# A change to a kernel

A Trainium2 kernel in Tile. Each change is traced through the code before it is run; then its result is given, and at the end why.

## The inputs

From the reference program:

~~~python
D_MODEL = 2048
BATCH = 1
SEQ = 256
DEPTH = 2
DEC_BATCH = 8
DEC_SEQ = 4
PAST_LEN = 2048
PAGE_SIZE = 128
N_MIX_LAYERS = (DEPTH + 1) // 2
N_SSM_LAYERS = DEPTH // 2
GLA_HEADS = 4
GLA_DK = D_MODEL // 16
GLA_DV = D_MODEL // 8
GLA_RANK = 16
GLA_LOGIT_NORM = 16.0
RET_HEADS = 4
RET_DK = D_MODEL // 16
RET_DV = D_MODEL // 8
GLA_KEY = GLA_HEADS * GLA_DK
GLA_VAL = GLA_HEADS * GLA_DV
RET_KEY = RET_HEADS * RET_DK
RET_VAL = RET_HEADS * RET_DV
D_MIX = GLA_VAL + RET_VAL
IN_COLS = 2 * GLA_KEY + 2 * GLA_VAL + GLA_RANK + 2 * RET_KEY + 2 * RET_VAL
CHUNK = 16
ROPE_BASE = 10000.0
S5_GROUP = 16
S5_GROUPS = D_MODEL // S5_GROUP
S5_STATE = 64
D_FF = 4 * D_MODEL
EPS = 1e-6
kernel_name = "hybrid_gla_retnet_s5_adaln_step"
~~~

The reference program's inputs, by name, type and shape:

~~~text
x_prompt: float32 [1, 256, 2048]
x_sample: float32 [8, 4, 2048]
state_gla: float32 [1, 8, 4, 128, 256]
state_ret: float32 [1, 8, 4, 128, 256]
state_s5_re: float32 [1, 8, 128, 64]
state_s5_im: float32 [1, 8, 128, 64]
c_prompt: float32 [1, 2048]
c_sample: float32 [8, 2048]
w_ada: float32 [2, 2, 2048, 6144]
b_ada: float32 [2, 2, 6144]
norm_pre: float32 [2, 2, 2048]
norm_post: float32 [2, 2, 2048]
w_in_mix: float32 [1, 2048, 6160]
w_gla_gk: float32 [1, 16, 512]
b_gla_gk: float32 [1, 512]
gla_head_norm: float32 [1, 4, 256]
ret_head_norm: float32 [1, 4, 256]
w_out_mix: float32 [1, 2048, 2048]
s5_lam_re: float32 [1, 128, 64]
s5_lam_im: float32 [1, 128, 64]
s5_log_dt: float32 [1, 128]
s5_b_re: float32 [1, 128, 64, 16]
s5_b_im: float32 [1, 128, 64, 16]
s5_c_re: float32 [1, 128, 16, 64]
s5_c_im: float32 [1, 128, 16, 64]
s5_d: float32 [1, 2048]
w_glu_a: float32 [1, 2048, 2048]
w_glu_b: float32 [1, 2048, 2048]
w_mlp_up: float32 [2, 2048, 8192]
w_mlp_down: float32 [2, 8192, 2048]
~~~

## The kernel

This version passes the check below. Parts that the changes do not touch are left out, as marked.

~~~python
import math
from contextlib import ExitStack
import numpy as np
import concourse.bass as bass
import concourse.tile as tile
from concourse import mybir
F32 = mybir.dt.float32
F32R = mybir.dt.float32r
I32 = mybir.dt.int32
AF = mybir.ActivationFunctionType
OP = mybir.AluOpType
AX = mybir.AxisListType
# ... lines 13 to 15 left out
NB, TS = 8, 4
NT = NP + NB * TS
# ... lines 18 to 31 left out
S_BM, S_GLA, S_RET, S_KM, S_END, S_KO = 0, 256, 384, 512, 520, 528
def _tables():
# ... lines 34 to 61 left out
    t[C_SMASK, :, S_KM:S_KM + 8] = ((p % 32)[:, None] // TS == np.arange(NB)[None, :])
# ... lines 63 to 84 left out
def _prep(a):
    a = {k: np.asarray(v) for k, v in a.items()}
    o = {}
    x = np.concatenate([a["x_prompt"].reshape(NP, D), a["x_sample"].reshape(NB * TS, D)], axis=0)
# ... lines 89 to 118 left out
    o["s5s"] = np.stack([a[k][0].reshape(NB, NPAIR, 128).transpose(2, 1, 0) for k in ("state_s5_re", "state_s5_im")],
# ... lines 120 to 132 left out
_OUTS = {
# ... lines 134 to 136 left out
    "o_s5p": (128, 2, NPAIR), "o_s5s": (128, 2, NPAIR, NB),
}
def build(tc, nc, d):
    mm = nc.tensor.matmul
    V, A, G = nc.vector, nc.scalar, nc.gpsimd
    E_ = mybir.EngineType
    es = ExitStack()
    const = es.enter_context(tc.tile_pool(name="const", bufs=1))
    rawp = es.enter_context(tc.tile_pool(name="raw", bufs=3))
    wp = es.enter_context(tc.tile_pool(name="w", bufs=4))
    c2p = es.enter_context(tc.tile_pool(name="c2", bufs=53))
    sp = es.enter_context(tc.tile_pool(name="small", bufs=3))
    mmp = es.enter_context(tc.tile_pool(name="mmp", bufs=2, space=PSUM))
    bp = es.enter_context(tc.tile_pool(name="bp", bufs=4, space=PSUM))
    ees = ExitStack()
    ep = ees.enter_context(tc.tile_pool(name="early", bufs=1, side="right"))
    aes = ExitStack()
    ap = aes.enter_context(tc.tile_pool(name="attn", bufs=1, side="right"))
    uid = [0]
    def nm(s):
        uid[0] += 1
        return f"{s}{uid[0]}"
    def c2(name="c", dt=F32, shape=(128, 2, NT)):
        return c2p.tile(list(shape), dt, name=nm(name), tag="c2")
    def pair():
        return mmp.tile([128, 2, 512], F32, name=nm("mm"), tag="mm")
    def bank(shape=(128, 512)):
        return bp.tile(list(shape), F32, name=nm("b"), tag="b")
# ... lines 165 to 178 left out
    def mod(n, l, s):
        if (n, l, s) not in mods:
            mods[n, l, s] = sp.tile([128, 16, 9], F32, name=nm(f"mod{n}"), tag=f"mod{n}", bufs=3 if n == "G" else 2)
        return mods[n, l, s]
    def load(src):
        raw = rawp.tile([128, 4, 512], F32, name=nm("raw"), tag="raw")
        nc.sync.dma_start(raw, src)
        return raw
    def split_w(raw, n=2, lo=(None, None)):
        out = []
        for hf in range(n):
            r = raw[:, 2 * hf:2 * hf + 2]
            wh = wp.tile([128, 2, 512], F32R, name=nm("wh"), tag="wh")
            A.copy(wh, r)
            wl = wp.tile([128, 2, 512], F32R, name=nm("wl"), tag="wl")
            (lo[hf] or V).tensor_sub(wl, r, wh.bitcast(F32))
            out.append((wh, wl))
        return out
    def split_a(t):
        hi = c2("hi", F32R)
        A.copy(hi, t)
# ... lines 200 to 202 left out
    def gran_mm(ps, halves, pr, acts, first, last, part=None):
        nk = len(acts)
        for k4 in range(nk) if part is None else (2 * part, 2 * part + 1):
            n = halves[0][0].shape[1]
            wh, wl = halves[k4 // n]
            hi, lo = acts[k4]
            for c in range(2):
                cs = slice(128 * (2 * pr + c), 128 * (2 * pr + c) + 128)
                o = ps[:, c, :NT]
                mm(o, wh[:, k4 % n, cs], hi, start=first and k4 == 0, stop=False)
                mm(o, wh[:, k4 % n, cs], lo, start=False, stop=False)
                mm(o, wl[:, k4 % n, cs], hi, start=False, stop=last and k4 == nk - 1)
    def chunks(pairs):
        return [(hi[:, c, :], lo[:, c, :]) for hi, lo in pairs for c in range(2)]
    def ada_mm(ps, blocks, n, raw):
        slot, kg = divmod(n, 4)
        for k4 in range(4):
            mm(ps[32 * k4:32 * k4 + 32, :], cpad[:, 4 * kg + k4, 18 - 9 * slot:50 - 9 * slot],
               raw[k4] if isinstance(raw, list) else raw[:, k4, :],
               start=n == 0, stop=n == 4 * len(blocks) - 1, tile_position=(0, 32 * k4))
# ... lines 223 to 225 left out
    def ada_end(ps, blocks):
        ev = c2("adae", shape=(128, 512))
        A.copy(ev, ps)
# ... lines 229 to 233 left out
        red = ep.tile([128, 4, 32], F32, name=nm("adar"), tag="adar", bufs=1)
        V.tensor_reduce(red, pt.rearrange("p (c j m) -> p c m j", c=4, j=4), axis=AX.X, op=OP.add)
        for slot, blk in enumerate(blocks):
            ada_out(blk, red[:, :, 9 * slot:9 * slot + 9])
        yield
    def ada_out(blk, v):
# ... lines 240 to 244 left out
        sl = slice(4 * eb, 4 * eb + 4)
        if nb < 4:
            V.tensor_add(mod("B", l, s)[:, sl, :], v, b)
            return
        t = ep.tile([128, 4, 9], F32, name=nm("adat"), tag="adat", bufs=2)
        V.tensor_add(t, v, b)
        if nb < 8:
            w = vec[:, V_PRE + g0:V_PRE + g0 + 4][:, :, None].to_broadcast([128, 4, 9])
            V.scalar_tensor_tensor(mod("A", l, s)[:, sl, :], t, 1.0, w, op0=OP.add, op1=OP.mult)
        else:
            w = vec[:, V_POST + g0:V_POST + g0 + 4][:, :, None].to_broadcast([128, 4, 9])
            V.tensor_mul(mod("G", l, s)[:, sl, :], t, w)
    def ada_group(blocks):
        ps = bank()
        for n in range(4 * len(blocks)):
            raw = load(ada_src(blocks, n))
            ada_mm(ps, blocks, n, raw)
            if n < 4 * len(blocks) - 1:
                yield
        for _ in ada_end(ps, blocks):
            pass
        yield 0
    def quarters(n):
        while True:
            if n > 0:
                yield [c2("adaw", shape=(128, 512)) for _ in range(4)]
            else:
                yield rawp.tile([128, 4, 512], F32, name=nm("raw"), tag="raw")
            n -= 1
    def ada_stream(groups, raws, depth=0):
        cnt = [0]
        src = iter([ada_src(g, n) for g in groups for n in range(4 * len(g))])
        held = []
        def ahead():
            if depth and cnt[0] >= depth and held:
                return
            cnt[0] += 1
            s_ = next(src, None)
            if s_ is not None:
                raw = next(raws)
                if isinstance(raw, list):
                    for k4, t in enumerate(raw):
                        nc.sync.dma_start(t, s_[:, k4])
# ... lines 288 to 294 stand in the diff
        for k, g in enumerate(groups):
            ps = bank()
            for n in range(4 * len(g)):
                ada_mm(ps, g, n, held.pop(0))
                ahead()
                yield 1
                if next(tail, "end") == "end":
                    ended.add(k - 1)
            tail = ada_end(ps, g)
        for _ in tail:
            yield 0
        ended.add(len(groups) - 1)
    ended = set()
    def drain(gen, n=10 ** 9):
        for _ in range(n):
            if next(gen, "end") == "end":
                break
    def newton(r, v):
        t = sp.tile([128, NT], F32, name=nm("t"), tag="rs", bufs=3)
        V.scalar_tensor_tensor(t, r, -0.5, r, op0=OP.mult, op1=OP.mult)
        V.tensor_mul(t, t, v)
        V.scalar_tensor_tensor(r, t, 1.5, r, op0=OP.add, op1=OP.mult)
    msq = sp.tile([128, NT], F32, name="msq", tag="msq", bufs=1)
    class Stat:
        def __init__(self, n_add=6):
            self.n, self.k, self.m = n_add, 0, 0
            self.acc = self.ps = self.due = None
        def total(self, t, end):
            self.ps = self.ps or bank((128, NT))
            for c in range(2):
                mm(self.ps, ones, t[:, c, :], start=self.m == 0 and c == 0, stop=end and c == 1)
            self.m += 1
        def add(self, t):
            self.k += 1
            sq = c2("sq")
            A.activation(sq, t, AF.Square)
            if self.due is not None:
                self.total(self.due, False)
                self.due = None
            if self.k > self.n:
                self.put(sq)
                return
            if self.k == 1:
                self.acc = sq
            else:
                V.tensor_add(self.acc, self.acc, sq)
            if self.k == self.n:
                self.put(self.acc)
        def put(self, t):
            if self.n and self.k < 8:
                self.due = t
            else:
                self.total(t, self.k == 8)
        def rstd(self, keep=False):
            r = sp.tile([128, NT], F32, name=nm("r"), tag="rs", bufs=3)
            v = msq if keep else sp.tile([128, NT], F32, name=nm("v"), tag="rs", bufs=3)
# ... lines 351 to 358 left out
    def modc(m, p):
        return m[:, 2 * p:2 * p + 2, 1:9][:, :, :, None].to_broadcast([128, 2, NB, TS])
# ... lines 361 to 364 left out
    def h_mod(t, p, l, s, act=False):
        mA, mB = mod("A", l, s), mod("B", l, s)
        for c in range(2):
            ch = 2 * p + c
            if act and c <= act - 1:
                A.activation(t[:, c, :NP], t[:, c, :NP], AF.Identity, bias=mB[:, ch, 0:1], scale=mA[:, ch, 0:1])
            else:
                V.tensor_scalar(t[:, c, :NP], t[:, c, :NP], mA[:, ch, 0:1], mB[:, ch, 0:1], op0=OP.mult, op1=OP.add)
        V.tensor_mul(smp(t), smp(t), modc(mA, p))
        V.tensor_add(smp(t), smp(t), modc(mB, p))
    def make_h(p, r, l, s, act=False):
        t = h_norm(p, r)
# ... lines 377 to 387 stand in the diff
            self.w = [c2("gs", shape=(128, 16, 32)), c2("gx", shape=(128, 16, 32))]
            for w in self.w:
                G.memset(w, 0.0)
            G.memset(self.w[0][:, :, 0:1], 1.0)
            G.tensor_mul(self.w[0][:, :, 1:10], self.g, self.g)
            G.tensor_copy(self.w[1][:, :, 1:10], self.g)
        def add(self, p, t):
            if self.last:
                self.st.add(t)
            else:
# ... lines 398 to 424 stand in the diff
                    V.tensor_mul(part, self.ps, self.sel[:, :NT])
                    self.st.ps = bank((128, NT))
                    mm(self.st.ps, self.sel[:, NT:NT + 128], part, start=True, stop=True)
# ... lines 428 to 438 stand in the diff
                        V.tensor_mul(t, t, bc2(r1))
                        (V if p % 2 else G).tensor_add(x[p], x[p], t)
                    for p in (1, 0, 2, 3, 4, 5, 6, 7):
                        A.dma_start(d["o_x"][:, 2 * p:2 * p + 2, :], x[p])
                    return None
                a = sp.tile([128, NT], F32, name=nm("a"), tag="rs", bufs=3)
                V.tensor_mul(a, sums[:, 1, :NT], r1)
                V.scalar_tensor_tensor(a, sums[:, 0, :NT], 2.0, a, op0=OP.mult, op1=OP.add)
                V.tensor_mul(a, a, r1)
                V.scalar_tensor_tensor(msq, a, 1.0 / D, msq, op0=OP.mult, op1=OP.add)
                V.tensor_scalar(msq, msq, EPS, None, op0=OP.max)
# ... lines 450 to 455 stand in the diff
                V.tensor_add(x[p], x[p], t)
            return r, update
# ... lines 458 to 463 stand in the diff
            self.hv[kg] = split_w(self.raw.pop(kg))
        def split_far(self, kg):
            raw, out = self.raw.pop(kg), []
            for k in range(4):
                wh, wl = c2("wh", F32R, shape=(128, 1, 512)), c2("wl", F32R, shape=(128, 1, 512))
                A.copy(wh, raw[:, k:k + 1])
                V.tensor_sub(wl, raw[:, k:k + 1], wh.bitcast(F32))
                out.append((wh, wl))
            self.hv[kg] = out
        def before(self, n, far=7):
            if n in (far, far - 1):
                self.w(n - far + 3)
            elif n in (far - 2, far - 3):
                self.split_far(n - far + 5)
            elif n == 1:
                self.w(0)
# ... lines 480 to 487 stand in the diff
                if k < 8:
                    update(k)
                    hs[k] = h_norm(k, r)
                if 0 <= k - 1 < 8:
                    lo = c2("lo", F32R)
                    V.tensor_sub(lo, hs.pop(k - 1), his[k - 1].bitcast(F32))
                    acts.extend(chunks([(his.pop(k - 1), lo)]))
                if k < 8:
                    h_mod(hs[k], k, l, 1, act=2)
                    his[k] = c2("hi", F32R)
                    A.copy(his[k], hs[k])
            with tc.manual_schedule(engines={E_.PE, E_.DVE, E_.Activation, E_.Pool}):
# ... lines 500 to 505 stand in the diff
                        gran_mm(ps[pr], self.hv[kg], pr, acts[4 * kg:4 * kg + 4], kg == 0, kg == 3)
# ... lines 507 to 513 stand in the diff
            slots = []
            for u in range(1, 17):
                slots += [("up", u, n) for n in range(4) if u < 16] + [("dn", u - 1, n) for n in range(4)]
            due = [0.0]
            def fill_in(rate):
                due[0] += rate
                while due[0] > 0:
                    due[0] -= next(fill, None) or 1
            def w_load(i):
                if i < len(slots):
                    k, u, n = slots[i]
                    self.raw[i] = load(d["g_up"][l, u, n] if k == "up" else d["g_dn"][l, n, u])
            def w_split(i):
                if i < len(slots):
                    hv[i] = split_w(self.raw.pop(i))
            def hidden(u, ps):
                hid[u] = []
                for pr in range(2):
# ... lines 532 to 534 left out
                    hid[u].append(split_a(t))
            acts, ps = self.head(r, update, fill)
            with tc.manual_schedule(engines={E_.PE, E_.SP}):
# ... lines 538 to 541 left out
                for i, (k, u, n) in enumerate(slots):
                    w_load(i + 2)
                    if i == len(slots) - 6 and not last:
                        sub.weights()
                    w_split(i + 1)
                    if k == "up":
                        for pr in range(2):
                            if n == 0:
                                ps[pr] = pair()
                            gran_mm(ps[pr], hv[i], pr, acts[4 * n:4 * n + 4], n == 0, n == 3)
                            fill_in(0.28 if side else 0.3)
                        if n == 3:
                            hidden(u, ps)
                        if side:
                            drain(side, 1)
                    else:
                        if n == 0:
                            ops = chunks(hid.pop(u))
                        g = kgran_(hv[i], ops, acc, n, u == 0, sub.add if u == 15 else None)
                        for _ in range(2):
                            drain(g, 2)
                            fill_in(0.28 if side else 0.3)
                        if side and n < 3:
                            drain(side, 1)
                    del hv[i]
# ... lines 567 to 573 stand in the diff
        t = c2("x")
        nc.sync.dma_start(t, src[:, 2 * p:2 * p + 2, :])
        return t
    st = Stat(7)
    first = ada_group([(0, 0, 0), (0, 0, 4)])
    for n in range(8):
# ... lines 580 to 584 left out
        if n == 6:
            r = st.rstd(keep=True)
        drain(first, 1)
    drain(first)
    def kgran_(hv, acts, acc, u, first, done=None):
        for pr in range(2):
            ps = pair()
            gran_mm(ps, hv, pr, acts, True, True)
            yield
            pi = 2 * u + pr
            if first:
                acc[pi] = c2("acc")
                A.copy(acc[pi], ps[:, :, :NT])
# ... lines 598 to 605 left out
    def ada_raws():
        while True:
            yield rawp.tile([128, 4, 512], F32, name=nm("raw"), tag="raw")
            yield ap.tile([128, 4, 512], F32, name=nm("raw"), tag="raw2", bufs=1)
    groups = [[(0, 0, kb), (0, 0, 4 + kb)] for kb in (1, 2, 3)] + [[(0, 0, 8), (0, 0, 9)], [(0, 0, 10), (0, 0, 11)]]
    groups += [[(0, 1, 0), (0, 1, 4), (0, 1, 1)], [(0, 1, 5), (0, 1, 2), (0, 1, 6)], [(0, 1, 3), (0, 1, 7)]]
    cond = ada_stream(groups, ada_raws())
    GK, GQ, GV, GG, RQ, RK, RV, RG = 0, 2, 4, 8, 12, 14, 16, 20
    glr = ap.tile([128, NT], F32, name="glr", tag="glr", bufs=1)
# ... lines 615 to 619 left out
    at = c2
# ... lines 621 to 628 left out
    def gla_log(hp, wgk):
        lt = at("l")
        for c in range(2):
            lg = bank((128, NT))
            h = 2 * hp + c
            mm(lg, wgk[:, 128 * h:128 * h + 128], glr, start=True, stop=True)
# ... lines 635 to 637 left out
        A.activation(g, g, AF.Exp, scale=-1.0)
        A.activation(g, g, AF.Ln, bias=ones[:, 0:1])
        V.scalar_tensor_tensor(g, lt, 0.0, g, op0=OP.min, op1=OP.subtract)
        return g
    def gla_smp(gs):
        t = at("smp", shape=(128, 3, H, 32))
        ls = ap.tile([128, H, NB, TS], F32, name="ls", tag="ls", bufs=1)
        for hp in range(2):
            sl = ls[:, 2 * hp:2 * hp + 2]
            V.tensor_copy(sl[:, :, :, 0], smp(gs[hp])[:, :, :, 0])
            for n in range(1, TS):
                V.tensor_add(sl[:, :, :, n], sl[:, :, :, n - 1], smp(gs[hp])[:, :, :, n])
# ... lines 650 to 653 left out
        V.tensor_sub(f3, ls[:, :, :, TS - 1:].to_broadcast([128, H, NB, TS]), ls)
        A.activation(t[:, 2], t[:, 2], AF.Exp, scale=1.0 / 16)
        dec = ap.tile([128, H, NB], F32, name="dec", tag="dec", bufs=1)
        V.tensor_copy(dec, t[:, 0].rearrange("p h (b t) -> p h b t", t=TS)[:, :, :, TS - 1])
        for hp in range(2):
            hs = slice(2 * hp, 2 * hp + 2)
# ... lines 660 to 663 left out
    def gla_elem(hp, g, o):
# ... lines 665 to 667 left out
        def cum(n):
# ... lines 669 to 672 left out
            V.tensor_tensor_scan(flat(t), mask.pop(n), flat(g), 0.0, op0=OP.mult, op1=OP.add)
            return t
        yield 1.5
        P_ = slice(0, NP)
# ... lines 677 to 687 left out
        A.activation(kb, kb, AF.Exp, scale=1.0 / 16)
        V.tensor_mul(kb, kb, k[:, :, P_])
        o.update(qa=qa, ka=ka, kb=kb)
        yield 1.5
        for n, size in ((1, 128), (2, 64), (3, 32)):
            t = cum(n)
            tb = blocks(t, size)
            nb = NP // (2 * size)
            ev = tb[:, :, :, 0]
            V.tensor_sub(ev, tb[:, :, :, 0, size - 1:size].to_broadcast([128, 2, nb, size]), ev)
            A.activation(t[:, :, :NP], t[:, :, :NP], AF.Exp, scale=1.0 / 16)
            V.tensor_mul(ev, ev, blocks(k, size)[:, :, :, 0])
            V.tensor_mul(tb[:, :, :, 1], tb[:, :, :, 1], blocks(q, size)[:, :, :, 1])
# ... lines 701 to 705 left out
        A.activation(tp, tp, AF.Exp, scale=1.0 / 16)
# ... lines 707 to 721 left out
    def gla_att(h, o):
        c = h % 2
        ps = bank((128, 384))
# ... lines 725 to 727 left out
        def blk(k_, q_, j0, m, i0, n):
            p0, off = loc(j0)
            mm(ps[p0:p0 + m, i0 + off:i0 + off + n], k_[:, c, j0:j0 + m], q_[:, c, i0:i0 + n],
               start=True, stop=True, tile_position=(0, p0))
# ... lines 732 to 742 left out
    def ret_att(h, o):
        c = h % 2
        ps = bank((128, 384))
        mm(ps[:, :256], o["k"][:, c, 0:128], o["q"][:, c, 0:256], start=True, stop=True)
        mm(ps[:, 256:], o["k"][:, c, 128:256], o["q"][:, c, 128:256], start=True, stop=True)
        t = at("att", shape=(128, 384))
        V.tensor_mul(t, ps, o["dm"].pop(h))
        return t
    def rstd_small(ss, n, scale):
        v = ap.tile([128, n], F32, name=nm("sv"), tag="sv", bufs=2)
        V.tensor_scalar(v, ss, scale, EPS, op0=OP.mult, op1=OP.add)
        s_ = ap.tile([128, n], F32, name=nm("ss"), tag="ss", bufs=2)
        A.activation(s_, v, AF.Sqrt)
        r_ = ap.tile([128, n], F32, name=nm("sr"), tag="sr", bufs=2)
# ... lines 757 to 762 left out
    def head_norm(kind, o_ps, out, gains):
        n = len(o_ps)
        if kind == 0:
            ss = ap.tile([128, n], F32, name=nm("hs"), tag="hs", bufs=2)
# ... lines 767 to 772 left out
        mv = ap.tile([128, 2, 2], F32, name=nm("mv"), tag="mv", bufs=2)
        for i, o_ in enumerate(o_ps):
            bs = ap.tile([128, 6], F32, name=nm("bs"), tag="bs", bufs=2)
# ... lines 776 to 784 left out
    def samples(kind, qs, ks, kos, dec):
# ... lines 786 to 789 left out
        ps = bank((32, 512))
# ... lines 791 to 804 left out
        ps = bank((32, 128))
# ... lines 806 to 808 left out
        s0 = S_GLA if kind == 0 else S_RET
# ... lines 810 to 879 left out
        for h in range(4):
            mm(os_[32 * h:32 * h + 32, :], ats[:, 32 * h:32 * h + 32],
               vst[h // 2].bitcast(F32)[0:64, 256 * (h % 2):256 * (h % 2) + 256], start=False, stop=True,
               tile_position=(0, 32 * h))
        gn = ap.tile([128, DV], F32, name=nm("gns"), tag="gns", bufs=1)
        nc.sync.dma_start(gn, d["hns"][:, kind, :])
        on = ap.tile([128, DV], F32, name=nm("ons"), tag="ons", bufs=1)
# ... lines 887 to 896 left out
    def head(kind, h, o, gn):
# ... lines 898 to 905 left out
        A.copy(vt, pv)
# ... lines 907 to 911 left out
        kt = ap.tile([128, 2, 128], F32, name=nm("ket"), tag="ket", bufs=2)
        if kind == 0:
            A.copy(kt, pk)
# ... lines 915 to 918 left out
        mm(po[:, 0, :], att[:, 0:128], vt[:, 0, :], start=True, stop=True)
        mm(po[:, 1, :], att[:, 128:256], vt[:, 0, :], start=True, stop=False)
        mm(po[:, 1, :], att[:, 256:384], vt[:, 1, :], start=False, stop=True)
        on = at("on", shape=(128, 2, DV))
# ... lines 923 to 925 left out
        for jb in range(2):
            mm(pf, kt[:, jb, :], vt[:, jb, :], start=jb == 0, stop=jb == 1)
        sf = at("sf", shape=(128, DV))
        A.copy(sf, pf)
# ... lines 930 to 941 left out
    def gla_start():
        wgk = at("wgk", shape=(128, 512))
        nc.sync.dma_start(wgk, d["w_gk4"])
        for _ in range(8):
# ... lines 946 to 984 left out
    slots = [("g_in", u, kb, 1, 1, kb == 0, 0) for kb in range(2) for u in range(8)]
# ... lines 986 to 989 left out
    raws, hvs = {}, {}
    def w_load(i):
        if i < len(slots):
            k, u, kb = slots[i][:3]
            raws[i] = load(d[k][u, kb])
    def w_split(i):
        if i < len(slots):
            hvs[i] = split_w(raws.pop(i), 2, (None, G))
    hops = {}
    hts = {}
    def make_block(kb):
        hops[kb] = []
        for pp in range(2):
            t = make_h(2 * kb + pp, r, 0, 0, act=True)
            x[2 * kb + pp] = None
            hops[kb].append(split_a(t))
            hts[2 * kb + pp] = t
    def low_rank(kb):
        gp = bank((128, NT))
        for pp in range(2):
            t = hts.pop(2 * kb + pp)
            for c in range(2):
                j = 2 * pp + c
                mm(gp[32 * j:32 * j + 32, :], wglr[:, 4 * kb + j, :], t[:, c, :], start=True, stop=True,
                   tile_position=(0, 32 * j))
# ... lines 1015 to 1027 left out
    def step(g, n=1):
        for _ in range(n):
            next(g, None)
    def need(first, n):
        while not all(pi in full for pi in range(first, first + n)):
            yield
    def attention():
        yield from gla_start()
        yield from gla_heads()
        busy.append(0)
# ... lines 1038 to 1041 left out
        busy.append(1)
        yield from ret_samples()
        busy.clear()
    sub = Sub(0, 0)
    yacc, late, oacts, ps = {}, [], {}, [None, None]
    att = attention()
    m = Mlp(0)
    with tc.manual_schedule(engines={mybir.EngineType.PE, mybir.EngineType.SP}):
        w_load(0)
        w_load(1)
        step(cond, 3)
        make_block(0)
        w_split(0)
        for i, (k, u, kb, start, stop, init, fin) in enumerate(slots):
            inp = k == "g_in"
            w_load(i + 2)
            if i == OUT + 6:
                sub.weights()
# ... lines 1060 to 1068 left out
            if i + 1 in (OUT, OUT + 8):
                for nkb in ((0, 1) if i + 1 == OUT else (2, 3)):
                    while 2 * nkb + 1 not in mixed or nkb // 2 not in ready:
                        step(att)
                    oacts[nkb] = chunks([split_a(mixed.pop(2 * nkb + n)) for n in range(2)])
            hv = hvs.pop(i)
            acts = chunks(hops[kb]) if inp else oacts[kb]
            acc = proj if inp else yacc
            for pr in range(2):
# ... lines 1078 to 1080 left out
                gran_mm(ps[pr], hv, pr, acts, start, stop, 0)
                fill_in(i)
                gran_mm(ps[pr], hv, pr, acts, start, stop, 1)
                if stop:
                    o_ = ps[pr][:, :, :NT]
                    if init:
                        acc[pi] = c2("acc")
                        A.copy(acc[pi], o_)
# ... lines 1089 to 1092 left out
                    elif fin:
                        late.append(pi)
                fill_in(i)
            if i in (6, 14, 15):
                n = {6: 1, 14: 2, 15: 3}[i]
                while n - 1 not in ended:
                    next(cond)
                make_block(n)
            while len(late) > 2:
                pi = late.pop(0)
                sub.add(pi, yacc[pi])
        while late:
            pi = late.pop(0)
            sub.add(pi, yacc[pi])
# ... lines 1107 to 1114 stand in the diff
    for n in ("mag4", "l4r", "l4i", "nl4i"):
        s5n[n] = const.tile([128, NPAIR], F32, name=f"s5{n}")
    s5end = const.tile([128, 2, NPAIR], F32, name="s5end")
    s5w = const.tile([128, 2, NPAIR], F32, name="s5w")
    s5tab = tc.dram_tile([16, 128, 2, 256], F32, name="s5tab")
# ... lines 1120 to 1123 left out
    pp_ = pes.enter_context(tc.tile_pool(name="s5pre", bufs=1, side="right"))
    def s5_pre():
        cnt = [0]
        def t64(dt=F32):
            cnt[0] += 1
            return pp_.tile([128, NPAIR], dt, name=nm("t64"), tag=f"t64{cnt[0]}")
        def ts(o, i, a, b=None, op0=OP.mult, op1=OP.add):
            V.tensor_scalar(o, i, a, b, op0=op0, op1=op1) if b is not None else V.tensor_scalar(o, i, a, None, op0=op0)
        def stt(o, i, a, j, op0=OP.mult, op1=OP.add):
            V.scalar_tensor_tensor(o, i, a, j, op0=op0, op1=op1)
        def exp_(o, v, w, wi):
            n, r_ = w
            ts(r_, v, 88.0, -87.0, OP.min, OP.max)
            ts(n, r_, 1.0 / math.log(2.0), MAGIC)
            ts(n, n, MAGIC, op0=OP.subtract)
            stt(r_, n, -0.693359375, r_)
            stt(r_, n, 2.12194440e-4, r_)
            ts(o, r_, 1.0 / 40320, 1.0 / 5040)
# ... lines 1142 to 1144 left out
            ts(o, o, 1.0, op0=OP.add)
            ts(n, n, 127.0, op0=OP.add)
# ... lines 1147 to 1162 left out
        ts(n, a, 1.0 / TWO_PI, MAGIC)
        ts(n, n, MAGIC, op0=OP.subtract)
# ... lines 1165 to 1169 left out
        ts(r_, r_, 0.5)
# ... lines 1171 to 1173 left out
        ts(sn, r2, 1.0 / f_(15) * -1, 1.0 / f_(13))
# ... lines 1175 to 1178 left out
        ts(cs, r2, 1.0 / f_(16), -1.0 / f_(14))
# ... lines 1180 to 1182 left out
        ts(cs, cs, 1.0, op0=OP.add)
        E = pp_.tile([128, 8, 2, NPAIR], F32, name="s5E")
        u, u2 = t64(), t64()
        def unit(c_, s_):
# ... lines 1187 to 1189 left out
            ts(u, u, -0.5, 1.5)
            V.tensor_mul(c_, c_, u)
            V.tensor_mul(s_, s_, u)
        def double(c_, s_, c, s):
            V.tensor_mul(u, s, s)
            ts(c_, u, -2.0, 1.0)
            V.tensor_mul(u, c, s)
            ts(s_, u, 2.0)
# ... lines 1198 to 1204 left out
        lam = [[t64() for _ in range(3)] for _ in range(3)]
        lam.append([s5n["l4r"], s5n["l4i"], s5n["nl4i"]])
# ... lines 1207 to 1218 left out
        for l_ in lam:
            ts(l_[2], l_[1], -1.0)
# ... lines 1221 to 1225 left out
        ts(nr, lam[0][0], 1.0, op0=OP.subtract)
        f = [{n: t64() for n in ("fr", "nfr", "nfi")} for _ in range(4)]
        for o, op in (("fr", OP.add), ("nfi", OP.subtract)):
            x_, y_ = ((nr, lam[0][1]) if o == "fr" else (lam[0][1], nr))
            V.tensor_mul(u, x_, lr)
# ... lines 1231 to 1233 left out
        ts(f[0]["nfi"], f[0]["nfi"], -1.0)
        ts(f[0]["nfr"], f[0]["fr"], -1.0)
        for m_ in range(1, 4):
# ... lines 1237 to 1243 left out
            ts(b_["nfr"], b_["fr"], -1.0)
        yield
        def turned(g, m_, ri, z):
            pt = bank()
            for ch in range(4):
                nc.tensor.transpose(pt[:, 128 * ch:128 * ch + 128], z[:, 4 * ch:4 * ch + 4], idn)
            t = c2("ft", shape=(128, 4, 128))
            A.copy(t.rearrange("p c n -> p (c n)"), pt)
# ... lines 1252 to 1256 left out
            saves.append(save)
        def lags(g, m_, zs, cts):
            pt = bank((128, 4, 32))
            for n, ct in enumerate(cts):
                for k in range(8):
                    ch, q = 2 * n + k // 4, k % 4
                    for ri in range(2):
                        mm(pt[32 * q:32 * q + 32, ch, :], zs[ri][:, 4 * ch + q].rearrange("p k i -> p (k i)"),
                           ct[:, k, ri, :], start=ri == 0, stop=ri == 1, tile_position=(0, 32 * q))
            t = pp_.tile([128, 4, 32], F32, name=nm("lag"), tag="lag", bufs=2)
            if m_ == 0:
                dd = pp_.tile([128, 4, 32], F32, name=nm("dd"), tag="dd", bufs=1)
# ... lines 1269 to 1271 left out
            else:
                A.copy(t, pt)
# ... lines 1274 to 1278 left out
        def later(n):
            while saves:
                saves.pop(0)()
            while len(late) > n:
                late.pop(0)()
        for g in range(4):
# ... lines 1285 to 1287 left out
            for p in (2 * g, 2 * g + 1):
                cts.append(c2("ct", shape=(128, 8, 2, 32)))
                nc.sync.dma_start(cts[-1], d["cz"][p])
            v_ = bt.rearrange("p r (q i) -> p r q i", i=16)
            for m_ in range(4):
                def fb(n):
                    return f[m_][n][:, 16 * g:16 * g + 16][:, :, None].to_broadcast([128, 16, 16])
                zs = []
                for ri, (na, nb) in enumerate((("fr", "nfi"), ("nfi", "nfr"))):
# ... lines 1297 to 1301 left out
                    for k in range(2):
                        ks = slice(64 * k, 64 * k + 64)
                        V.tensor_add(z[ks, :, k], m[ks, 0], m[ks, 1])
                    zs.append(z)
                    yield
                    late.append(lambda a=(g, m_, ri, z): turned(*a))
                    if ri:
                        late.append(lambda a=(g, m_, list(zs), list(cts)): lags(*a))
                    later(1)
        while late or saves:
# ... lines 1312 to 1328 left out
        for k0_ in (5, 2):
            cs_ = [c2(n_, shape=(128, NPAIR, 8)) for n_ in ("tc", "ts")]
# ... lines 1331 to 1333 left out
            for k in range(3):
                n = 1 << k
                lo, hi_ = slice(0, n), slice(n, 2 * n)
# ... lines 1337 to 1343 left out
            parts.append(cs_)
        for g in range(8):
            sl = slice(8 * g, 8 * g + 8)
            def ab(n_, ri):
                t = parts[n_][ri][:, sl]
                return (t[:, :, None, :] if n_ else t[:, :, :, None]).to_broadcast([128, 8, 8, 8])
            m_ = c2("m1", shape=(128, 8, 8, 8))
            for ri in range(2):
# ... lines 1352 to 1355 left out
                V.tensor_copy(s5end[:, ri, sl], t[:, :, 7, 7])
# ... lines 1357 to 1360 left out
    fill1 = ada_stream([blocks[n:n + 3] for n in range(0, 12, 3)], quarters(48), 48)
    rbs, tabs, s0s = {}, {}, {}
    def s5_load(p):
        for ch in (2 * p, 2 * p + 1):
            rbs[ch] = [c2("rb", shape=(128, 2, 2, 128)) for _ in range(2)]
            for k in range(2):
                nc.sync.dma_start(rbs[ch][k], s5b[ch, :, 2 * k:2 * k + 2])
# ... lines 1368 to 1383 stand in the diff
        return t.rearrange("p c (s k) -> p c s k", s=TS)
    def s5_h(p):
        update(p)
        t = c2("h")
        t4 = by_step(t)
# ... lines 1389 to 1391 left out
        for c in range(2):
            ch, o = 2 * p + c, t4[:, c, :, :64]
            if c == 0:
                A.activation(o, o, AF.Identity, bias=mB[:, ch, 0:1], scale=mA[:, ch, 0:1])
            else:
                V.tensor_scalar(o, o, mA[:, ch, 0:1], mB[:, ch, 0:1], op0=OP.mult, op1=OP.add)
        for fn, m in ((V.tensor_mul, mA), (V.tensor_add, mB)):
            fn(t4[:, :, :, 64:], t4[:, :, :, 64:], m[:, 2 * p:2 * p + 2, 1:9][:, :, None, :].to_broadcast([128, 2, TS, NB]))
        hf[p] = t4
        h4[p] = c2("h4", shape=(128, 4, 2, 72))
        for q in range(4):
            for s_ in range(TS):
                o, i = h4[p][32 * s_:32 * s_ + 32, q], t4[32 * q:32 * q + 32, :, s_]
                if p == 0 and s_ % 2:
                    V.tensor_copy(o, i)
                else:
                    A.copy(o, i)
        nc.sync.dma_start(xsaves[1][:, 2 * p:2 * p + 2, :], x[p])
    def s5_in(ch):
        p, c = ch // 2, ch % 2
        rb = rbs.pop(ch)
        vps[ch] = [bank((128, 4, 72)) for _ in range(2)]
        for ri in range(2):
            for q in range(4):
# ... lines 1416 to 1428 stand in the diff
        x_ = c2("xs", shape=(128, 2, 4, 72))
        s0 = s0s[p][:, :, 4 * c:4 * c + 4]
# ... lines 1431 to 1443 stand in the diff
        so = s5p.tile([128, 2, 4, NB], F32, name=nm("so"), tag="so", bufs=2)
        V.tensor_add(so[:, 0], u[:, 0, 0], v[0][:, :, 64:])
        V.scalar_tensor_tensor(so[:, 1], v[1][:, :, 64:], -1.0, u[:, 0, 1], op0=OP.mult, op1=OP.subtract)
        G.dma_start(d["o_s5s"][:, :, sl], so)
        V.tensor_sub(a[:, 0], a[:, 0], a[:, 1])
        V.tensor_add(a[:, 1], b[:, 0], b[:, 1])
        def fl(t):
            return t.rearrange("p r q n -> p (r q n)")
        V.tensor_tensor_scan(fl(b), fl(cf), fl(a), 0.0, op0=OP.mult, op1=OP.add)
        A.copy(s5w[:, :, sl], b[:, :, :, 63])
        V.tensor_mul(fl(a), fl(b), tb.rearrange("p r n -> p (r n)"))
        for ri in range(2):
            V.tensor_mul(b[:, ri], b[:, ri], t4[1 - ri])
        V.tensor_add(x_[:, 0, :, 1:64], a[:, 0, :, :63], a[:, 1, :, :63])
        V.tensor_sub(x_[:, 1, :, 1:64], b[:, 1, :, :63], b[:, 0, :, :63])
        xs[ch] = x_
    def s5_out(ch):
        p, c = ch // 2, ch % 2
        yb = bank((128, TS, 72))
        yf = yb.rearrange("p s k -> p (s k)")
        qs = [slice(32 * q, 32 * q + 32) for q in range(4)]
        o = xs.pop(ch)
        lag = lgs[p]
        for m_ in range(4):
            for q, w in enumerate(qs):
                mm(yf[w, 72 * m_:], lag[w, c, m_, :], hf[p][w, c, :TS - m_].rearrange("p s k -> p (s k)"),
                   start=m_ == 0, stop=False, tile_position=(32 * q, 32 * q))
        for t_ in range(TS):
            for ri in range(2):
                for q, w in enumerate(qs):
                    mm(yb[w, t_, :], cls[p][t_][:, 4 * c + q, ri, :], o[:, ri, q, :], start=False,
                       stop=t_ == TS - 1 and ri == 1, tile_position=(0, 32 * q))
        if c == 0:
            zs[p] = c2("z")
        A.activation(zs[p][:, c].rearrange("p (k s) -> p s k", s=TS), yb, AF.Gelu_apprx_tanh)
# ... lines 1479 to 1488 stand in the diff
        nc.sync.dma_start(lgs[p], s5k[2 * p:2 * p + 2].rearrange("c p m n -> p c m n"))
# ... lines 1490 to 1496 stand in the diff
            if which:
                A.activation(t, t, AF.Sigmoid)
                V.tensor_mul(accs[0][pi], accs[0][pi], t)
                del accs[1][pi]
                late.append(pi)
        return f
    glu = []
    for b, size in enumerate(S5B):
        for g in range(8):
            glu.append((b, g % 2, g // 2, (S5E[b] - size) // 2, size // 2))
    G0, NG = 3, 2
    ops, hvs = {}, {}
    def glu_load(i):
# ... lines 1510 to 1512 left out
        raws[i] = raw = rawp.tile([128, 4, 512], F32, name=nm("raw"), tag="raw")
        for k in range(nk):
            nc.sync.dma_start(raw[:, 2 * k:2 * k + 2], d["g_glu"][w_, u, k0_ + k])
    def glu_split(i):
        if i < len(glu):
            hvs[i] = split_w(raws.pop(i), glu[i][-1], (None, None))
    def glu_steps(gi):
        b, w_, u, k0_, nk = glu[gi]
        if b not in ops:
            ops.clear()
            ops[b] = chunks([zact.pop(k0_ + k) for k in range(nk)])
        glu_load(gi + 2)
        if gi == len(glu) - 10:
            sub.weights()
# ... lines 1527 to 1531 left out
        g = kgran_(hvs.pop(gi), ops[b], accs[w_], u, b == 0, glu_done(w_) if b == len(S5B) - 1 else None)
        for _ in range(2):
            drain(g, 2)
            add_late(2)
            yield
    def s5_slot(s):
# ... lines 1538 to 1549 left out
        if s == G0 - 1:
            glu_load(0)
            glu_load(1)
        if s < 16:
            s5_in(s)
# ... lines 1555 to 1560 stand in the diff
        if 0 <= s - 1 < 16:
            s5_out(s - 1)
        if s % 2 == 0 and 2 <= ahead < 8:
            s5_h(ahead)
        next(g, None)
        if s == G0 - 1:
# ... lines 1567 to 1573 stand in the diff
    late = []
    m = Mlp(1)
    def add_late(keep):
        while len(late) > keep:
            pi = late.pop(0)
            sub.add(pi, accs[0][pi])
    def s5_last():
# ... lines 1581 to 1583 left out
        V.tensor_mul(e[0], s5w[:, 0], s5end[:, 0])
        V.tensor_mul(e[1], s5w[:, 1], s5end[:, 1])
        V.tensor_add(out[:, 0], e[0], e[1])
        V.tensor_mul(e[1], s5w[:, 0], s5end[:, 1])
        V.tensor_mul(e[2], s5w[:, 1], s5end[:, 0])
# ... lines 1589 to 1597 stand in the diff
            if s == 18:
                s5_last()
# ... lines 1600 to 1607 stand in the diff
def kernel(**inputs):
    import concourse.bacc as _bacc
    import concourse.tile as _tile
    from concourse.bass_utils import run_bass_kernel_spmd as _run
    arrays = _prep(inputs)
# ... lines 1613 to 1616 left out
    for name, shape in _OUTS.items():
# ... lines 1618 to 1623 left out
    def state(a):
        return np.ascontiguousarray(a.transpose(0, 3, 2, 1, 4).reshape(1, NB, H, DK, DV))
    def s5p(n):
        return np.ascontiguousarray(o["o_s5p"][:, n].T.reshape(1, 1, 128, 64))
    def s5s(n):
        return np.ascontiguousarray(o["o_s5s"][:, n].transpose(2, 1, 0).reshape(1, NB, 128, 64))
    return (np.ascontiguousarray(xo[:NP].reshape(1, NP, D)), np.ascontiguousarray(xo[NP:].reshape(NB, TS, D)),
            o["o_glap"].reshape(1, 1, H, DK, DV), state(o["o_glas"]),
            o["o_retp"].reshape(1, 1, H, DK, DV), state(o["o_rets"]),
            s5p(0), s5s(0), s5p(1), s5s(1))
~~~

## The check

Each version is built for the chip and then run in the instruction-level simulator with its race detector on. The run must end, and the outputs must be finite and agree with the reference within bounds. A version can fail by a data race, a semaphore race, a deadlock, NaN or inf, wrong values, a read of memory that it has not written, or a refusal by the build. The simulator fills memory that was never written with NaN and refuses most reads of bytes that still belong to an earlier tile. Tile gives a tile its slot at its first write; tiles of one tag take their slots in the order in which the code first writes them, while other ready work may be reordered; a deadlock over slots is found when the kernel is built.

## Change 1, to the kernel above

~~~diff
--- before.py
+++ after.py
@@ -288,7 +288,7 @@
                 else:
                     nc.sync.dma_start(raw, s_)
                 held.append(raw)
-        for _ in range(2):
+        for _ in range(3 if depth else 2):
             ahead()
         yield 2
         tail = iter(())
@@ -377,11 +377,12 @@
         h_mod(t, p, l, s, act)
         return t
     class Sub:
-        def __init__(self, l, s, last=False):
+        def __init__(self, l, s, last=False, keep=1):
+            self.keep = keep
             self.g = mod("G", l, s)
             self.st = Stat()
             self.y, self.last = {}, last
-            self.ps = self.due = None
+            self.ps, self.due = None, []
             self.n = 0
         def weights(self):
             self.sel = cst(C_SEL)
@@ -398,27 +399,27 @@
                 sq, m = c2("sq"), c2("xy")
                 A.activation(sq, t, AF.Square)
                 V.tensor_mul(m, x[p], t)
-                self.cross()
-                self.due = p, sq, m
+                self.due.append((p, sq, m))
+                self.cross(self.keep)
             G.tensor_mul(t[:, :, :NP], t[:, :, :NP], self.g[:, 2 * p:2 * p + 2, 0:1].to_broadcast([128, 2, NP]))
             G.tensor_mul(smp(t), smp(t), modc(self.g, p))
             self.y[p] = t
-        def cross(self):
-            if self.due is None:
-                return
+        def cross(self, keep=0):
             self.ps = self.ps or bank((128, NT))
-            p, *ts = self.due
-            for k in range(2):
-                for c in range(2):
-                    q = 2 * k + c
-                    mm(self.ps[32 * q:32 * q + 32, :], self.w[k][:, 2 * p + c, :], ts[k][:, c, :], start=self.n == 0,
-                       stop=self.n == 7, tile_position=(0, 32 * q))
-            self.n += 1
-            self.due = None
-        def finish(self, fill=None, prep=None):
-            step = (lambda: drain(fill, 1)) if fill else (lambda: None)
+            while len(self.due) > keep:
+                p, *ts = self.due.pop(0)
+                for k in range(2):
+                    for c in range(2):
+                        q = 2 * k + c
+                        mm(self.ps[32 * q:32 * q + 32, :], self.w[k][:, 2 * p + c, :], ts[k][:, c, :], start=self.n == 0,
+                           stop=self.n == 7, tile_position=(0, 32 * q))
+                self.n += 1
+        def finish(self, fill=None, prep=(None, None), hold=False, more=1):
+            step = (lambda n=1: drain(fill, n)) if fill else (lambda n=1: None)
             with tc.manual_schedule(engines={E_.PE, E_.DVE, E_.Activation, E_.Pool}):
                 A.activation(sp.tile([128, 1], F32, name=nm("set"), tag="set", bufs=1), ones[:, :1], AF.Abs_reciprocal_sqrt)
+                if prep[0]:
+                    prep[0]()
                 if not self.last:
                     self.cross()
                     part = c2("part", shape=(128, NT))
@@ -428,11 +429,10 @@
                     sums = pair()
                     mm(sums[:, 1, :NT], self.sel[:, NT + 128:NT + 256], part, start=True, stop=True)
                     mm(sums[:, 0, :NT], ones[64:], part[64:], start=True, stop=True, tile_position=(64, 0))
-                step()
+                if prep[1]:
+                    prep[1]()
+                step(more)
                 r1 = self.st.rstd()
-                if prep:
-                    prep()
-                step()
                 if self.last:
                     for p in (0, 1, 2, 4, 3, 6, 5, 7):
                         t = self.y[p]
@@ -450,6 +450,9 @@
                 r = c2("r2", shape=(128, NT))
                 A.activation(r, msq, AF.Abs_reciprocal_sqrt)
                 newton(r, msq)
+                if hold:
+                    r0, r1 = r1, c2("r1", shape=(128, NT))
+                    V.tensor_copy(r1, r0)
             def update(p):
                 t = self.y.pop(p)
                 V.tensor_mul(t, t, bc2(r1))
@@ -458,6 +461,7 @@
     class Mlp:
         def __init__(self, l):
             self.l, self.hv, self.raw = l, {}, {}
+            self.prep = (self.prep0, self.prep1)
         def w(self, kg):
             self.raw[kg] = load(d["g_up"][self.l, 0, kg])
         def split(self, kg):
@@ -480,8 +484,18 @@
             elif n == 0:
                 self.w(1)
                 self.split(0)
-        def prep(self):
-            self.split(1)
+        def prep0(self):
+            raw = self.raw[1]
+            self.hv[1] = []
+            for hf in range(2):
+                wh = wp.tile([128, 2, 512], F32R, name=nm("wh"), tag="wh")
+                A.copy(wh, raw[:, 2 * hf:2 * hf + 2])
+                self.hv[1].append((wh, wp.tile([128, 2, 512], F32R, name=nm("wl"), tag="wl")))
+        def prep1(self, hf=0):
+            wh, wl = self.hv[1][hf]
+            V.tensor_sub(wl, self.raw[1][:, 2 * hf:2 * hf + 2], wh.bitcast(F32))
+            if hf:
+                del self.raw[1]
         def head(self, r, update, fill):
             l, acts, hs, his, ps = self.l, [], {}, {}, [None, None]
             def ahead(k):
@@ -500,6 +514,8 @@
                 for kg in range(4):
                     for k in ((0, 1, 2), (3, 4), (5, 6), (7, 8))[kg]:
                         ahead(k)
+                        if k == 0:
+                            self.prep1(1)
                     for pr in range(2):
                         if kg == 0:
                             ps[pr] = pair()
@@ -507,7 +523,7 @@
                     drain(fill, 1)
             self.hv.clear()
             return acts, ps
-        def run(self, r, update, fill, last=False, side=None, after=None, prep=None):
+        def run(self, r, update, fill, last=False, side=None, after=None, prep=(None, None), hold=False, more=1):
             l = self.l
             sub = Sub(l, 1, last)
             hid, acc, hv = {}, {}, {}
@@ -567,7 +583,9 @@
                 drain(fill)
             if side:
                 drain(side)
-            return sub.finish(after, prep)
+            if after:
+                drain(after, 1)
+            return sub.finish(after, prep, hold, more)
     x = []
     xsaves = [None, tc.dram_tile([128, 16, NT], F32, name="xsave")]
     def x_load(src, p):
@@ -1107,8 +1125,9 @@
         drain(cond)
     aes.close()
     _b = [(0, 1, 8 + n) for n in range(4)] + [(1, 0, 4 * k + n) for n in range(4) for k in range(2)]
-    fill = ada_stream([_b[n:n + 3] for n in range(0, 12, 3)], quarters(0), 2)
-    r, update = sub.finish(fill, m.prep)
+    fill = ada_stream([_b[n:n + 3] for n in range(0, 12, 3)], quarters(3), 3)
+    drain(fill, 1)
+    r, update = sub.finish(fill, m.prep, more=3)
     TWO_PI = 2 * math.pi
     MAGIC = 1.5 * 2.0 ** 23
     s5n = {}
@@ -1368,16 +1387,21 @@
     def s5_tload(ch):
         tabs[ch] = c2("tab", shape=(128, 2, 256))
         nc.sync.dma_start(tabs[ch], s5tab[ch])
+    def s5_s0(p):
+        if p < 8:
+            s0s[p] = c2("s0", shape=(128, 2, 8, NB))
+            nc.sync.dma_start(s0s[p], d["s5s"][:, :, 8 * p:8 * p + 8])
     def s5_first():
         s5_load(0)
+        s5_s0(0)
         s5_tload(0)
         s5_tload(1)
-    r, update = m.run(r, update, fill, side=s5_pre(), after=fill1, prep=s5_first)
+    r, update = m.run(r, update, fill, side=s5_pre(), after=fill1, prep=(s5_first, None), hold=True, more=3)
     pes.close()
     ses = ExitStack()
     s5p = ses.enter_context(tc.tile_pool(name="s5", bufs=1, side="right"))
     zact = {}
-    hf, h4, vps, xs, cls, lgs, zs = ({} for _ in range(7))
+    hf, h4, vps, xs, cls, lgs, zs, s5st = ({} for _ in range(8))
     S5B = (2, 4, 4, 4, 2)
     S5E = [sum(S5B[:k + 1]) for k in range(len(S5B))]
     def by_step(t):
@@ -1416,13 +1440,11 @@
                 mm(vps[ch][ri][:, q, :], rb[q // 2][:, q % 2, ri, :], h4[p][:, q, c, :], start=True, stop=True)
         if c:
             del h4[p]
-    def s5_scan(ch):
+    def s5_state(ch):
+        if ch > 15:
+            return
         p, c = ch // 2, ch % 2
-        v = vps.pop(ch)
-        tb = tabs.pop(ch)
         sl = slice(4 * ch, 4 * ch + 4)
-        t4 = [tb[:, k].rearrange("p (q n) -> p q n", q=4) for k in range(2)]
-        a, b = (c2(n_, shape=(128, 2, 4, 64)) for n_ in "mb")
         cf = c2("cf", shape=(128, 2, 4, 64))
         G.memset(cf[:, :, :, 0:1], 0.0)
         A.copy(cf[:, :, :, 1:], s5n["mag4"][:, sl][:, None, :, None].to_broadcast([128, 2, 4, 63]))
@@ -1431,13 +1453,22 @@
         G.memset(x_[:, :, :, 0:1], 0.0)
         A.copy(x_[:, 0, :, 64:], s0[:, 0])
         A.mul(x_[:, 1, :, 64:], s0[:, 1], -1.0)
-        u = s5p.tile([128, 2, 2, 4, NB], F32, name=nm("u"), tag="u", bufs=2)
+        u = s5p.tile([128, 2, 2, 4, NB], F32, name=nm("u"), tag="u", bufs=3)
         def lam(n_):
             return s5n[n_][:, sl][:, :, None].to_broadcast([128, 4, NB])
         for ri in range(2):
             G.tensor_mul(u[:, 0, ri], x_[:, ri, :, 64:], lam("l4r"))
             G.tensor_mul(u[:, 1, ri], x_[:, 1 - ri, :, 64:], lam("nl4i" if ri else "l4i"))
         G.tensor_add(u[:, 0], u[:, 0], u[:, 1])
+        s5st[ch] = cf, x_, u
+    def s5_scan(ch):
+        p, c = ch // 2, ch % 2
+        v = vps.pop(ch)
+        tb = tabs.pop(ch)
+        sl = slice(4 * ch, 4 * ch + 4)
+        t4 = [tb[:, k].rearrange("p (q n) -> p q n", q=4) for k in range(2)]
+        a, b = (c2(n_, shape=(128, 2, 4, 64)) for n_ in "mb")
+        cf, x_, u = s5st.pop(ch)
         for ri in range(2):
             V.tensor_mul(a[:, ri], v[ri][:, :, :64], t4[ri])
             V.tensor_mul(b[:, ri], v[ri][:, :, :64], t4[1 - ri])
@@ -1479,10 +1510,6 @@
         if c:
             del hf[p], cls[p], lgs[p]
             zact[p] = split_a(zs.pop(p))
-    def s5_s0(p):
-        if p < 8:
-            s0s[p] = s5p.tile([128, 2, 8, NB], F32, name=nm("s0"), tag="s0", bufs=3)
-            nc.sync.dma_start(s0s[p], d["s5s"][:, :, 8 * p:8 * p + 8])
     def s5_sload(p):
         s5_s0(p + 1)
         lgs[p] = c2("lag", shape=(128, 2, 4, 32))
@@ -1490,7 +1517,7 @@
         cls[p] = [c2("cl", shape=(128, 8, 2, 32)) for _ in range(4)]
         for t_ in range(4):
             nc.sync.dma_start(cls[p][t_].rearrange("p q r i -> p (q r i)"), s5c[p, t_])
-    sub = Sub(1, 0)
+    sub = Sub(1, 0, keep=2)
     accs = ({}, {})
     def glu_done(which):
         def f(pi, t):
@@ -1555,6 +1582,7 @@
         next(g, None)
         if s < 16:
             s5_scan(s)
+            s5_state(s + 2)
         if s >= 1:
             drain(fill1, 1)
         next(g, None)
@@ -1567,7 +1595,7 @@
             glu_split(0)
         next(g, None)
         if s >= 1:
-            drain(fill1, 1 + (s % 4 == 2))
+            drain(fill1, 1 + (s % 4 == 2 or s < 6))
         for _ in g:
             pass
     raws = {}
@@ -1589,9 +1617,10 @@
         V.tensor_sub(out[:, 1], e[1], e[2])
         G.dma_start(d["o_s5p"], out)
     with tc.manual_schedule(engines={E_.PE, E_.SP}):
+        s5_state(0)
         s5_h(0)
+        s5_state(1)
         s5_h(1)
-        s5_s0(0)
         s5_load(1)
         for s in range(G0 + len(glu) // NG):
             s5_slot(s)
@@ -1600,8 +1629,9 @@
     add_late(0)
     drain(fill1)
     ses.close()
-    fill = ada_stream([[(1, 1, 8), (1, 1, 9)], [(1, 1, 10), (1, 1, 11)]], quarters(0), 2)
-    r, update = sub.finish(fill, m.prep)
+    fill = ada_stream([[(1, 1, 8), (1, 1, 9)], [(1, 1, 10), (1, 1, 11)]], quarters(3), 3)
+    drain(fill, 1)
+    r, update = sub.finish(fill, m.prep, more=3)
     m.run(r, update, fill, last=True)
     ees.close()
     es.close()
~~~

### Trace

1. The diff in order.
 - `ada_stream`: three loads ahead when `depth` is set.
 - `Sub`: `due` becomes a list with `keep`, `cross(keep)` loops, and `finish` takes a `prep` pair, `hold` and `more`. `hold` adds a `c2` tile `r1`.
 - `Mlp`: `prep0`/`prep1` replace `prep`; `prep1(1)` runs inside `head`; `run` passes the new arguments and drains `after` once.
 - First `fill`: `quarters(3), 3`, so its first three loads are `c2` tiles.
 - `s5_s0` moves from pool `s5` to tag `c2`, and is called in `s5_first`.
 - `s5_scan` is divided: `s5_state(ch)` makes `cf`, `x_`, `u` (bufs 3), called two chunks ahead.
 - `Sub(1, 0, keep=2)`, faster `fill1` drains, `s5_state(0)` and `s5_state(1)` before the loop, and the last `fill` like the first.

2. Is any cross product lost in `Sub`? Entries are appended, and `cross(keep)` pops while `len > keep`. With keep=1, add 1 leaves one entry, add 2 issues n=0, add 8 issues n=6. `finish` calls `cross()` with keep 0 and issues n=7, the stop. With keep=2, add 8 issues n=5 and `finish` issues n=6 and n=7. `start` falls at n==0 only. The group is complete.

3. Are both `wl` tiles of kg=1 written before they are read? `prep0` writes both `wh` halves, `prep[1]()` runs `prep1(0)`, and `head` runs `prep1(1)` at k==0, before kg=1 reads `self.hv[1]`. Tags `wh` and `wl` have 4 slots each: two from `split(0)`, two from kg=1. `raw[1]` lives longer, but `rawp` has three slots, and the first three ada loads now use `c2`. This closes.

4. Does `ada_stream` keep its order with depth 3? Three loads are made, then `ahead()` returns while `held` is not empty. The third pop empties it, and the fourth load comes from `rawp`. `fill1` has depth 48 and 48 loads, so every pop is followed by a load: three loads stay held, of four `c2` tiles each. That is 12 slots standing, against 8 before.

5. Is the new `u` lifetime covered? `s5_state(s + 2)` follows `s5_scan(s)`, so chunks s+1 and s+2 are alive, with s's readers possibly pending. That is three, as `bufs=3`. `s5_state(0)` reads `s0s[0]` from `s5_first`. `s5_state(2)` in slot 0 reads `s0s[1]`, made by `s5_sload(0)`, whose call lies in left-out lines; nothing is concluded from it. The arithmetic is the old one on the same engines, in SBUF only.

6. Does `c2`, still `bufs=53`, hold the added lives? In slots 8 to 10 the additions are fill1 +4, `r1` +1 until the last `update`, `cf` and `x_` of two chunks +4, and `s0` at times +1. Calibration uses the passing version at slot 8, in `s5_scan(8)`.
 - Pairs 4 to 7 hold two tiles each, as x and y, if their `update` has not yet run, or as h and h4: 8. `s5_h` exchanges two for two, so the value of `ahead` does not matter.
 - `hf[3]` 1, `cls[3]` and `lgs[3]` 5, `r2` 1, the rb tiles of chunk 9: 2.
 - `xs[7]` 1, this scan's a, b, cf, x_: 4, `zs[3]` 1.
 - The table of chunk 8: 1.
 - `ops[1]`, pairs 1 and 2 as hi and lo: 4. Batch 1 covers glu 8 to 15, slots 7 to 10.
 - `accs`, 2 times 8, all made in slots 3 to 6: 16.
 - fill1: 8.
 The sum is 52, and 53 with the next table, without anything more that the left-out head of `s5_slot` loads.

7. The same moment in the new code, after `s5_state(10)`: 8 + 1 + 5 + `r2`, `r1` 2 + rb 2 + table 1 + `xs[7]`, `xs[8]` 2 + state 9 and 10 4 + `zs[3]` 1 + `ops` 4 + `accs` 16 + fill1 12 = 58, again without anything more that the head loads. That exceeds 53, but must it lock? `s5_out(7)` needs none of the blocked tiles and can go on PE, freeing `cls[3]`, `lgs[3]`, `hf[3]` and `xs[7]`: seven. So slot 8 alone does not prove a cycle.

8. The count is carried to the end of slot 9, with everything up to there granted and run.
 - x and y of pairs 6, 7, if their `update` has not yet run: 4; `hf[4]`, `hf[5]`, `h4[5]`: 3.
 - `cls[4]`, `lgs[4]`: 5, read again by `s5_out(9)` in slot 10.
 - `r2` and `r1`: 2, if `update` and `s5_h` have not yet run for all pairs.
 - `xs[9]` 1, `zs[4]` 1, half filled.
 - cf and x_ of chunks 10 and 11: 4.
 - `ops[1]` 4, still read by glu 14 and 15 in slot 10; `zact[3]` 2.
 - `accs` 16, read until the last batch.
 - fill1: slots 1 to 9 consume 24 more loads after the first 3, so 27 of 48 are used and three are held: 12.
 The sum is 54 with no rb tile or table counted. If pairs 6 and 7 have already become h and h4, the number is the same.

9. Can a later instruction free one of these? `s5_out(9)` and glu 14 and 15 are PE work of slot 10. PE and SP are under `tc.manual_schedule`, so they follow `s5_in(10)` on PE, which reads `rbs[10]`. If the rb tiles of pair 5 come later in the code, they stand behind the blocked tile, as one tag's first writes go in code order. If they were loaded earlier, they add 4 and the sum is 58. The fill's next ada_mm would release four tiles, but it stands behind `s5_in(10)` as well. In the first case the release depends on work behind the blocked allocation; in the second the sum is further above the slots.

10. Does the faster drain help? Each `fill1` step pops one load and makes another until load 48 is issued, near slot 17, so the standing 12 is untouched in slots 8 to 10. Moving `s0` out of pool `s5` and widening `u` changes nothing in tag `c2`.

11. The `Sub` lists, `prep` division and stream order close. What remains is tag `c2`: a count of 52 to 53, the left-out loads apart, grows by about nine, and around slots 9 and 10 the pinned tiles exceed the slots, with PE order likely blocking the releases. The weak point is the left-out head of `s5_slot`, though either placement of its loads leaves the count above 53. The forecast is a slot deadlock found at the build.

Verdict before the run: it deadlocks (chance of passing: 17 in 100).

### Result

The version deadlocked.

~~~text
DeadlockException: Deadlock detected!
Tile mm2634_18001 (needed by I-18002, InstMatmult from kernel.py::212) is waiting for a slot of tag 'mm' of pool 'mmp' (bufs=2); all of that tag's slots are held by mm2620_17880, mm2632_17986.
Tile adaw2618_17874 (needed by I-17878, InstDMACopy from kernel.py::287) is waiting for a slot of tag 'c2' of pool 'c2' (bufs=53); all of that tag's slots are held by acc2468_17136, acc2480_17195, acc2487_17267, acc2489_17282, acc2515_17359, acc2528_17419, acc2538_17520, acc2540_17535, acc2558_17599, acc2574_17669, acc2581_17741, acc2583_17756, acc2609_17834, adaw2584_17762, adaw2585_17763, adaw2586_17764, adaw2587_17765, adaw2588_17774, adaw2589_17775, adaw2590_17776, adaw2591_17777, adaw2616_17872, adaw2617_17873, cf2562_17620, cf2613_17855, cl2599_17796, cl2600_17797, cl2601_17798, cl2602_1 [cut]
If the tiles on a line above must be live at the same time, raise bufs= for their tag or give some of them another tag.
  line 1649, in kernel: with _tile.TileContext(nc) as tc:
~~~

## Trying a fix

Steps 7 and 11 found it: `c2` is over-subscribed. The message comes earlier than step 8's slot 9: `adaw2618` finds 53 slots full, with 13 `acc` tiles, ten `adaw`, `cf2562` and `cf2613` in the cut list. `mm2620` and `mm2632` likely await `acc` tiles queued behind it.

~~~diff
--- before.py
+++ after.py
@@ -289,5 +289,5 @@
                     nc.sync.dma_start(raw, s_)
                 held.append(raw)
-        for _ in range(3 if depth else 2):
+        for _ in range(3 if depth == 3 else 2):
             ahead()
         yield 2
@@ -448,9 +448,10 @@
                 V.scalar_tensor_tensor(msq, a, 1.0 / D, msq, op0=OP.mult, op1=OP.add)
                 V.tensor_scalar(msq, msq, EPS, None, op0=OP.max)
-                r = c2("r2", shape=(128, NT))
+                rr = c2("r2")
+                r = rr[:, 0, :]
                 A.activation(r, msq, AF.Abs_reciprocal_sqrt)
                 newton(r, msq)
                 if hold:
-                    r0, r1 = r1, c2("r1", shape=(128, NT))
+                    r0, r1 = r1, rr[:, 1, :]
                     V.tensor_copy(r1, r0)
             def update(p):
@@ -1390,5 +1391,8 @@
     def s5_s0(p):
         if p < 8:
-            s0s[p] = c2("s0", shape=(128, 2, 8, NB))
+            if p:
+                s0s[p] = s5p.tile([128, 2, 8, NB], F32, name=nm("s0"), tag="s0", bufs=3)
+            else:
+                s0s[p] = c2("s0", shape=(128, 2, 8, NB))
             nc.sync.dma_start(s0s[p], d["s5s"][:, :, 8 * p:8 * p + 8])
     def s5_first():
@@ -1449,5 +1453,5 @@
         G.memset(cf[:, :, :, 0:1], 0.0)
         A.copy(cf[:, :, :, 1:], s5n["mag4"][:, sl][:, None, :, None].to_broadcast([128, 2, 4, 63]))
-        x_ = c2("xs", shape=(128, 2, 4, 72))
+        x_ = s5p.tile([128, 2, 4, 72], F32, name=nm("xs"), tag="xs", bufs=4)
         s0 = s0s[p][:, :, 4 * c:4 * c + 4]
         G.memset(x_[:, :, :, 0:1], 0.0)
~~~

`fill1` returns to 8 standing tiles, `r1` shares the tile of `r2`, and `x_` and the later `s0` leave `c2`. What stays extra is one prefetched `cf` beyond the old count. Four `xs` slots cover chunks s-1 to s+2. The risk is space: pool `s5` gains 9216 bytes per partition for `xs` and 1536 for `s0`, likely within what `attn` and `s5pre` gave back. Left-out readers of `r` must accept a slice. Chance of passing: 72 in 100.

The patched version passed the check.

The run confirms that the demand now fits `c2`, so the patch cures the fault, for the simulator; it was not run on a chip. No run tested a hunk alone. "one prefetched `cf`" is short: after `s5_state(s + 2)` two stand, and `keep=2` holds another `sq` and `xy`. Given up is the third load ahead of `fill1`. That pool `s5` had the space was a guess at left-out lines, borne out.

## Why change 1 failed

The rule is stated under The check: tiles of one tag are first written in code order. The copies `acc[pi] = c2("acc")` that empty the `mm` pairs therefore queue behind a prefetch tile of the same tag, and the PE order fixed by `manual_schedule` stops the work that would free others.

The earlier passing kernel was protected by two loads ahead, by `cf` and `x_` made inside the scan, and by `s0` in `s5p`.

On a chip. The build stops while the instructions are being ordered, so no program exists and nothing reaches a chip.

The trace in hindsight. Steps 6 to 9 decided it, by counting standing `c2` tiles.

Step 10 is false: "Moving `s0` out of pool `s5` ... changes nothing in tag `c2`". Every `s0` tile became a `c2` tile, and the sum 58 leaves it out.

Step 11 is false: "around slots 9 and 10". Glu 0 to 5 make 12 `acc` tiles by slot 5, so the 13 held put the stop in slot 6, in the first batch. The reported block is on `mm` pairs, where step 9 had PE waiting at `s5_in(10)`. The state that steps 8 and 9 count, at the end of slot 9, is never reached.

Step 8 rested on left-out lines for when `update` and `s5_h` run, and step 9 for when the rb tiles load. The failing run settles that `c2` runs out; it does not test what steps 2, 3 and 5 closed. The patched version keeps the `Sub` lists, the `prep` division and `u` with three slots, and it passed.

To carry over. When a change adds standing tiles to a tag, by a deeper prefetch, an earlier first write or a move from another pool, count that tag's standing tiles over all its users at each point of the code, the slots where accumulators pile up included. Check whether the copies that empty PSUM need a slot behind the prefetch.
